# A change to a kernel

A Trainium2 kernel in raw Bass. Each change is traced through the code before it is run; then its result is given, and at the end why.

## The inputs

From the reference program:

~~~python
D_MODEL = 1024
BATCH = 1
SEQ = 256
DEPTH = 2
DN_ALPHA = (2.0 * DEPTH) ** 0.25
DN_BETA = (8.0 * DEPTH) ** -0.25
LN_EPS = 1e-5
NEG_INF = -1e30
D_FF = 256 * ((8 * D_MODEL // 3 + 255) // 256)
MACARON_WEIGHT = 0.5
CONV_CH = D_MODEL
CONV_WIDTH = 31
SSM_D_INNER = D_MODEL
SSM_HEAD_DIM = 64
SSM_HEADS = SSM_D_INNER // SSM_HEAD_DIM
SSM_GROUPS = 4
SSM_HEADS_PER_GROUP = SSM_HEADS // SSM_GROUPS
SSM_STATE = 128
SSM_CONV_WIDTH = 4
SSM_CHUNK = 256
SSM_CONV_DIM = SSM_D_INNER + 2 * SSM_GROUPS * SSM_STATE
NSA_HEAD_DIM = 64
NSA_HEADS = D_MODEL // NSA_HEAD_DIM
NSA_KV_HEADS = 4
NSA_GQA = NSA_HEADS // NSA_KV_HEADS
CMP_LEN = 32
CMP_STRIDE = 16
CMP_HIDDEN = 2 * NSA_HEAD_DIM
SEL_BLOCK = 64
N_SELECT = 16
WINDOW = 512
Q_BLOCK = 64
FORCED_SCORE = 1e4
ROPE_THETA = 10000.0
N_BRANCH = 3
A_IN = 2 * CONV_CH
B_IN = 2 * SSM_D_INNER + 2 * SSM_GROUPS * SSM_STATE + SSM_HEADS
C_IN = NSA_HEADS * NSA_HEAD_DIM + 6 * NSA_KV_HEADS * NSA_HEAD_DIM + 3 * NSA_HEADS
def setup_inputs(seed=0):
    out = dict(first_inputs(seed))
    for name, value in second_inputs(seed + 1).items():
        if name != "x":
            out[name + "_2"] = value
    return out
def setup_inputs(seed=0):
    import zlib
    import numpy as np
    out = dict(_drawn_inputs(seed))
    spreads = {}
    factors = {'ada_b': 8.0,
     'conv_a_b': 8.0,
     'norm_a_g': 8.0,
     'norm_a_b': 8.0,
     'ssm_conv_b': 8.0,
     'ssm_a_log': 2.668,
     'ssm_d': 6.433,
     'ssm_norm_w': 8.0,
     'cmp_pe_k': 8.0,
     'cmp_pe_v': 8.0,
     'cmp_k_w1': 8.0,
     'cmp_k_w2': 8.0,
     'cmp_v_w1': 4.925,
     'cmp_v_w2': 4.173,
     'norm_mix_2': 3.054,
     'att_q_norm_2': 8.0,
     'att_k_norm_2': 8.0,
     'att_sinks_2': 61.792,
     'm_head_norm_2': 7.019}
    for name, (base, spread) in spreads.items():
        noise = np.random.default_rng([zlib.crc32(name.encode()), seed]).standard_normal(out[name].shape)
        drawn = base * np.exp(spread * noise) if base else spread * noise
        out[name] = __import__('jax').numpy.asarray(drawn.astype(out[name].dtype))
    for name, factor in factors.items():
        out[name] = (out[name] * factor).astype(out[name].dtype)
    return out
~~~

## The kernel

This version passes the check below. Parts that the changes do not touch are left out, as marked.

~~~python
from contextlib import ExitStack
import numpy as np
import concourse.bass as bass
from concourse import mybir
F32 = mybir.dt.float32
F32R = mybir.dt.float32r
BF16 = mybir.dt.bfloat16
ALU = mybir.AluOpType
ACT = mybir.ActivationFunctionType
AX = mybir.AxisListType.X
P = 128
S = 256
D = 1024
ND = D // P
DEPTH = 2
RING = 9
# ... lines 17 to 20 left out
NF2 = FF2 // P
# ... lines 22 to 57 left out
E_GATE = 19
E_BR = E_GATE + 16
E_OUT = E_BR + 8
E_FFN = E_OUT + 8
N2 = E_FFN + 2 * NF2
# ... lines 63 to 84 left out
MIX2 = E_BR
def offsets(parts):
    at, out = 0, {}
# ... lines 88 to 96 left out
CON = offsets([("ident", 128), ("mean", 128), ("ones", 128), ("neg", 128), ("tri", 384), ("eps", 1), ("eps2", 1),
# ... lines 98 to 101 left out
def constants():
    f = np.float32
    p = np.arange(P)
    con = np.zeros((P, CON["all"]), f)
    def put(a, off, name, v):
        a[:, off[name]:off[name] + v.shape[1]] = v
    put(con, CON, "ident", np.eye(P, dtype=f))
    put(con, CON, "mean", np.full((P, P), 1.0 / D, f))
    put(con, CON, "ones", np.ones((P, P), f))
    put(con, CON, "neg", np.where(p[None, :] > p[:, None], NEG, 0.0))
    tri = (p[:, None] <= p[None, :]).astype(f)
# ... lines 113 to 119 stand in the diff
    for m in range(P):
        d = m % 64
        rot[m + 32 if d < 32 else m - 32, m] = -1.0 if d < 32 else 1.0
    dup = np.zeros((2, P, P), f)
    for par in range(2):
        for m in range(P):
            dup[par, par * 64 + m % 64, m] = 1.0
    put(con1, CON1, "rot", rot)
    put(con1, CON1, "dup", np.concatenate([dup[0], dup[1]], 1))
    put(con1, CON1, "rdup", np.concatenate([rot @ dup[0], rot @ dup[1]], 1))
    half = 32
# ... lines 131 to 139 left out
    put(con2, CON2, "blk", np.kron(np.eye(2), np.full((64, 64), 1.0 / 64)))
# ... lines 141 to 160 left out
class Modulation:
    def __init__(self, sem):
        self.landed = [sem(f"ada_landed{k}") for k in range(ND)]
        self.used, self.summed, self.columns = sem("ada_used"), sem("ada_summed"), sem("ada_columns")
        self.rows, self.mixed = sem("ada_rows"), sem("ada_mixed")
    def group(self, l, stage, it=0):
        return l * 9 + 2 + 3 * stage + it
    def summed_group(self, l, q, it):
        return l * 6 + 2 + 3 * q + it
class Stream:
    def __init__(self, per_layer, landed, done, base=0):
        self.n, self.landed, self.done, self.base = per_layer, landed, done, base
    def first(self, l):
        return self.base + l * self.n
    def slot(self, l, i):
        return (self.first(l) + i) % RING
    def landed_value(self, l, i, rounds=0):
# ... lines 178 to 183 stand in the diff
    sq=40, var=5, sd=5, sg=8, glu=8, copied=23, aconv=8, xconv=16, xsilu=16, kpe=2, rotp=12, rope=12,
    gelu=1, kc1=1, kcr=1, kc2=1, kcmp=1, vb=1, vbc=1, anrs=8, anorm=8, pv=8, outsg=3, gcopy=24, outm=24, dtexp=1, dtv=1,
    dtt=1, dttc=1, acs=1, acsc=1, xt=4, xdt=4, cb=4, cbm=4, bc=16, ee=16, arg=16, mm=16, yh=16, ysil=8, bnorm=8,
    cs=2, csr=2, cmx=2, cex=2, cp=2, ct=2, ptc=2, sc=16, nmx=16, ex=16, pr=16, tr=16, ptt=16, oc=4, vtt=2)
# ... lines 188 to 194 stand in the diff
    return (DEPTH * SIGNALS1[name] if name in SHARED else 0) + l * SIGNALS2[name] + k
class Buffers:
    pass
def memory(nc, ctx):
    def sb(name, n, dt=F32):
        return ctx.enter_context(nc.sbuf_tensor(name, [P, n], dt))
    def typed_twice(name, n):
        with nc.sbuf_tensor(name, [P, n], F32) as whole:
            pass
        return whole, sb(name + "_parts", n, F32R)
    m = Buffers()
    def tiles(a, n):
# ... lines 207 to 213 left out
    m.h, m.uhi = tiles(h[:], ND), tiles(hparts[:], ND)
    u, ulo = typed_twice("u", ND * S)
    m.u, m.ulo = tiles(u[:], ND), tiles(ulo[:], ND)
# ... lines 217 to 232 left out
    kv, kvr = typed_twice("kv", 2048)
# ... lines 234 to 241 left out
    m.con = sb("con", CON["all"])
    m.con_of = lambda name, n=P, at=0: m.con[:, CON[name] + at:CON[name] + at + n]
# ... lines 244 to 257 left out
    m.uhi_ffn = tiles(acr[:], ND)
    m.sq = tiles(eb[:], ND)
    m.silu = tiles(pt[:, 0:768], 3)
    slots = lambda a, places: [a[:, at:at + S] for at in places]
    HID, HIDHI = (768, 1024, 1360), (1664, 1920, 2256)
    m.hid, m.hidlo, m.hidhi = slots(pt, HID), slots(ptr, HID), slots(ptr, HIDHI)
    m.apad = tiles(ap_[:], ND)
    m.merged = tiles(ap_[:, 0:ND * S], ND)
    m.oT_hi, m.oT_lo = tiles(xp_parts[:, 0:2048], ND), tiles(qr_parts[:], ND)
    m.merged_hi, m.merged_lo = tiles(xp_parts[:, 2048:4096], ND), tiles(xc_parts[:, 0:2048], ND)
    m.ac = tiles(ac[:], ND)
    m.oT = m.ac
    m.xpad = tiles(xp[:], NXB)
    m.xdt = xp[:, 0:2048].rearrange("p (a f) -> p a f", a=2)
    m.yb = tiles(xp[:, 2048:4096], ND)
    m.xc = tiles(xc[:], NXB)
    m.pcmp = cmp_[:, 0:1024].rearrange("p (a h n) -> p a h n", a=2, h=16)
    m.ptc = cmp_[:, 1024:2048].rearrange("p (g t) -> p g t", g=4)
    m.z = tiles(z[:], ND)
# ... lines 277 to 292 left out
    m.nmx = small[:, 436:444].rearrange("p (b r) -> p b r", b=2)
# ... lines 294 to 307 left out
    m.gate2 = tiles(xp[:, 0:4096], 16)
# ... lines 309 to 316 left out
    m.ptt = pt[:].rearrange("p (b k r q) -> p b k r q", b=4, k=2, r=4)
# ... lines 318 to 330 left out
    m.ow = kv[0:4, 0:2048].rearrange("p (k t) -> p k t", k=8)
# ... lines 332 to 340 left out
    m.ps = ctx.enter_context(nc.psum_tensor("ps", [P, 8, 512], F32))
    return m
def chunk_of(m, i):
    at = ((m.first + i) % RING) * 1024
# ... lines 345 to 348 left out
    at = ((m.first + i) % HIGH) * 1024
    return m.high[:, at:at + 1024]
def low_of(m, i):
    at = ((m.first + i) % RING) * 1024
    return m.low[:, at:at + 1024]
def product3(mm, out, m, i, k, xh, xl, start, stop, cols=(0, P), **kw):
    a, b = k * P + cols[0], k * P + cols[1]
    hi, lo = high_of(m, i)[:, a:b], low_of(m, i)[:, a:b]
    mm(out, hi, xh, start=start, stop=False, **kw)
    mm(out, hi, xl, start=False, stop=False, **kw)
    return mm(out, lo, xh, start=False, stop=stop, **kw)
# ... lines 360 to 370 left out
def two(ps, bank, a=0, n=256):
    return ps[:, bank, a:a + 2 * n].rearrange("p (n t) -> p n t", n=2)
def stream_weights(sp, m, source, stream):
# ... lines 374 to 378 left out
    whole = DEPTH * stream.n // RING
# ... lines 380 to 390 left out
        last = mm(m.ps[:, 7, j:j + 1], m.ada_acc[:, j * P:(j + 1) * P], m.con_of("ones", 1), start=True, stop=True)
# ... lines 392 to 401 left out
        last = nc.tensor.transpose(m.ps[:, 3, a * P:(a + 1) * P], m.ada_rows[:, a * P:(a + 1) * P], m.con_of("ident"))
    return last
def tensor1(nc, t, m, sem, stream, ada):
    ps, con = m.ps, m.con_of
    landed, done = stream.landed, stream.done
    mm = nc.tensor.matmul
    def layer(l):
        m.first = stream.first(l)
        at = lambda name, k: l * SIGNALS1[name] + k
        landed_at = lambda i, rounds=0: stream.landed_value(l, i, rounds)
        done_at = lambda i, rounds=0: stream.done_value(l, i, rounds)
# ... lines 413 to 434 left out
        def ffn(q, cb):
# ... lines 436 to 439 left out
            def up(i, f, fk):
                for c in range(2):
                    t.wait_ge(sem["lo"], at("lo", 2 * NF * q + 2 * fk + c + 1))
# ... lines 443 to 446 left out
            def up_first(i):
                t.wait_ge(sem["lo"], at("lo", 2 * NF * q + 2))
                ends = pair_by_tiles(t, mm, m, [ps[:, 4 + 2 * c, c * S:(c + 1) * S] for c in range(2)], (i, i + 1),
                                     m.uhi_ffn, m.ulo, lambda k: t.wait_ge(sem["uhi"], at("uhi", 28 * q + k + 1)),
                                     lambda k: t.wait_ge(sem["ulo"], at("ulo", 28 * q + k + 1)))
                ends[0].then_inc(done, 1)
                ends[1].then_inc(done, 1)
            def down(i, f, fk, last=False):
                t.wait_ge(sem["lo_g"], at("lo_g", q * (NF + FRONT) + fk + 1))
                t.wait_ge(sem["hidlo"], at("hidlo", q * NF + fk + 1))
# ... lines 457 to 478 left out
        for n in range(8):
# ... lines 480 to 483 left out
            if n == 0:
                low_made(C_GLU + 1)
                ends = pair_by_tiles(t, mm, m, [ps[:, unit(3 * c), c * S:(c + 1) * S] for c in range(2)], (C_GLU, C_GLU + 1),
                                     m.uhi, m.ulo, lambda k: t.wait_ge(sem["uhi"], at("uhi", 8 + k + 1)),
                                     lambda k: t.wait_ge(sem["ulo"], at("ulo", 8 + k + 1)))
# ... lines 489 to 493 left out
            if n == 2:
                t.wait_ge(ada.rows, l + 1)
# ... lines 496 to 538 left out
        def project_gate_a(n):
# ... lines 540 to 544 left out
            elif n >= 2:
                t.wait_ge(sem["gcopy"], at("gcopy", n - 1))
# ... lines 547 to 554 left out
        def project_a(n):
            if n == 0:
                t.wait_ge(sem["gcopy"], at("gcopy", 8))
# ... lines 558 to 651 left out
        for a in range(2):
            t.wait_ge(sem["xdt"], at("xdt", 2 * a + 2))
            for h in range(16):
                lo = 64 * (h % 2)
# ... lines 656 to 660 left out
        t.wait_ge(sem["outm"], at("outm", 3))
# ... lines 662 to 677 left out
        for h in range(16):
# ... lines 679 to 683 left out
            if h < 15:
                if r == 0:
                    if g == 0:
                        t.wait_ge(sem["csr"], at("csr", 2))
                    else:
                        t.wait_ge(sem["outm"], at("outm", 4 + g))
                elif r == 1:
                    t.wait_ge(sem["cbm"], at("cbm", g + 1))
                elif r == 2:
                    if g == 0:
                        t.wait_ge(sem["arg"], at("arg", 1))
                    else:
                        t.wait_ge(sem["gcopy"], at("gcopy", 8 + 2 * g))
                else:
                    t.wait_ge(sem["gcopy"], at("gcopy", 9 + 2 * g))
# ... lines 699 to 715 left out
            if h == 15:
                for k in range(2):
                    if k == 0:
                        t.wait_ge(sem["gcopy"], at("gcopy", 15))
# ... lines 720 to 730 left out
        def scores(i):
            g, a, b = i // 4, (i // 2) % 2, i % 2
            kl = P * (a + 1)
            if i >= 2:
                t.wait_ge(sem["ex"], at("ex", i - 1))
            for r in range(4):
                h = 4 * g + r
                lo = 64 * (h % 2)
                last = mm(score_view(ps, i, a)[:, place_of(r)], m.qr[lo:lo + 64, h // 2, a * P:(a + 1) * P],
                          m.kr[lo:lo + 64, b, g, 0:kl], start=True, stop=True)
            last.then_inc(sem["sc"], 1)
        def turn(i):
            a = (i // 2) % 2
            t.wait_ge(sem["pr"], at("pr", i + 1))
            if i >= 1:
                t.wait_ge(sem["ptt"], at("ptt", i))
# ... lines 747 to 750 left out
            last.then_inc(sem["tr"], 1)
        def values(i2):
            g, a = i2 // 2, i2 % 2
            o = ps[:, 0, :].rearrange("p (i t) -> p i t", i=2)
            if a == 0:
                if g >= 1:
                    t.wait_ge(sem["oc"], at("oc", g))
                for i in range(2):
                    mm(o[:, i], m.vb[:, g, i], m.ptc[:, g], start=i == 0, stop=False, skip_group_check=True)
            t.wait_ge(sem["ptt"], at("ptt", 2 * i2 + 2))
            for b in range(2):
                for k in range(a + 1):
                    for par in range(2):
                        last = mm(o[64 * par:64 * par + 64, :, a * P:(a + 1) * P],
                                  m.vt[:, b, k, g * 64:(g + 1) * 64],
                                  m.ptt[:, (2 * i2 + b) % 4, k, 2 * par:2 * par + 2], start=False, stop=a == 1 and b == 1 and k == 1,
                                  skip_group_check=True)
            last.then_inc(sem["pv"], 1)
# ... lines 769 to 778 left out
        def split_output(i, out, xh, xl, ready):
            t.wait_ge(sem["lo_m"], at("lo_m", mix1(i) - FRONT + 1))
            for k in range(ND):
                if ready is not None:
                    t.wait_ge(sem["ulo"], at("ulo", ready(k)))
# ... lines 784 to 788 left out
        t.wait_ge(sem["outm"], at("outm", 8))
        t.wait_ge(sem["gcopy"], at("gcopy", 16))
# ... lines 791 to 797 left out
        for i in range(16):
            if i + 2 < 16:
                scores(i + 2)
            if i == 0:
                t.wait_ge(sem["gcopy"], at("gcopy", 17))
                gate_product(2, 1)
                t.wait_ge(sem["ysil"], at("ysil", 8))
                t.wait_ge(sem["gcopy"], at("gcopy", 18))
            elif i % 2 == 0 and i <= 10:
                t.wait_ge(sem["outm"], at("outm", 8 + i // 2))
                gate_product(2 + i // 2, 1)
            elif i % 2 == 1:
                if i <= 11:
                    t.wait_ge(sem["gcopy"], at("gcopy", 19 + i // 2))
                else:
                    t.wait_ge(sem["outm"], at("outm", 8 + i // 2))
# ... lines 814 to 816 left out
            if i == 14:
                t.wait_ge(sem["ex"], at("ex", 15))
                t.wait_ge(sem["oc"], at("oc", 3))
# ... lines 820 to 825 left out
        t.wait_ge(sem["ex"], at("ex", 16))
# ... lines 827 to 829 left out
        t.wait_ge(sem["oc"], at("oc", 4))
# ... lines 831 to 833 left out
        for n in range(4, 8):
            t.wait_ge(sem["outm"], at("outm", 13 + n))
            split_output(C_PC + n, ps[:, unit(j), 0:S], m.oT_hi, m.oT_lo, (lambda k: 16 + k // 2 + 1) if n == 4 else None)
            j += 1
        for n in range(8):
            if n < 4:
                t.wait_ge(sem["outm"], at("outm", 21 + n))
# ... lines 841 to 856 left out
def scalar1(nc, a, m, sem, stream, ada, par_source, aside, con_source, con_b, next_hi):
    ps, con = m.ps, m.con_of
    landed, done = stream.landed, stream.done
    act = nc.scalar.activation
    def layer(l):
        m.first = stream.first(l)
        at = lambda name, k: l * SIGNALS1[name] + k
        landed_at = lambda i, rounds=0: stream.landed_value(l, i, rounds)
        done_at = lambda i, rounds=0: stream.done_value(l, i, rounds)
        par = lambda name, at=0, n=1: m.par[:, PAR1[name] + at:PAR1[name] + at + n]
        bank = lambda j: 4 + j % 4
        def high(i, rounds=0):
            made = next_hi if i >= N1 and l == DEPTH - 1 else sem["hi"]
            act(high_of(m, i), chunk_of(m, i), ACT.Copy).then_inc(made, 1)
# ... lines 871 to 879 left out
        def whole_h(i):
            for n in range(ND):
                a.wait_ge(sem["whole"], at("whole", 8 * i + n + 1))
                last = act(m.h[:, n], m.h[:, n], ACT.Identity, bias=m.entry[:, 32 * i + 24 + n:32 * i + 25 + n])
            last.then_inc(sem["based"], 1)
        def later_high(i, rounds=0):
            a.wait_ge(landed[stream.slot(l, i)], landed_at(i, rounds))
            a.wait_ge(done, done_at(i - HIGH, rounds))
# ... lines 888 to 894 left out
                a.wait_ge(sem["hid"], at("hid", q * NF + fk + 1))
                act(m.hidhi[f % 3], m.hid[f % 3], ACT.Copy).then_inc(sem["hidhi"], 1)
# ... lines 897 to 1012 left out
            act(m.gate_a[:, n], ps[:, 2 + n % 2, 0:S], ACT.Copy).then_inc(sem["gcopy"], 1)
# ... lines 1014 to 1036 left out
        act(m.gate_a[:], m.gate_a[:], ACT.Sigmoid).then_inc(sem["outsg"], 1)
# ... lines 1038 to 1068 left out
                    ACT.Copy).then_inc(sem["gcopy"], 1)
# ... lines 1070 to 1083 left out
        last.then_inc(sem["outsg"], 1)
        a.wait_ge(sem["var"], at("var", 3))
        act(m.sd, ps[:, 0, 0:S], ACT.Sqrt, bias=con("eps", 1)).then_inc(sem["sd"], 1)
        def exps(i):
            k = (i // 2) % 2
            a.wait_ge(sem["nmx"], at("nmx", i + 1))
            if i >= 2:
                a.wait_ge(sem["tr"], at("tr", i - 1))
            for r in range(4):
                last = act(m.e[:, i % 2, r, 0:P * (k + 1)], score_view(ps, i, k)[:, r], ACT.Exp,
                           bias=m.nmx[:, i % 2, r:r + 1], accum_out=m.sums[:, i % 2, r:r + 1])
            last.then_inc(sem["ex"], 1)
        def turned(i):
            k = (i // 2) % 2
            a.wait_ge(sem["tr"], at("tr", i + 1))
            if i >= 4:
                a.wait_ge(sem["pv"], at("pv", (i - 4) // 2 + 1))
            act(m.ptt[:, i % 4, 0:k + 1].rearrange("p k r q -> p k (r q)"), ps[:, 2:3 + k, :], ACT.Copy)\
                .then_inc(sem["ptt"], 1)
        def heads_out(g):
            a.wait_ge(sem["pv"], at("pv", 2 * g + 2))
            act(m.oT_hi[:, 2 * g:2 * g + 2], two(ps, 0), ACT.Copy).then_inc(sem["uhi"], 1)
            act(m.oT[:, 2 * g:2 * g + 2], two(ps, 0), ACT.Copy).then_inc(sem["oc"], 1)
        def merged_high(n):
            a.wait_ge(sem["outm"], at("outm", 16 + n + 1))
# ... lines 1109 to 1111 left out
            act(m.gate_c[:, n], ps[:, bank_, 0:S], ACT.Copy).then_inc(sem["gcopy"], 1)
# ... lines 1113 to 1133 left out
        act(m.gate_c[:], m.gate_c[:], ACT.Sigmoid).then_inc(sem["outsg"], 1)
# ... lines 1135 to 1160 left out
        last = nc.vector.tensor_scalar(m.ada_acc, m.ada[k], c, None, ALU.mult)
    else:
        last = nc.vector.scalar_tensor_tensor(m.ada_acc, m.ada[k], c, m.ada_acc, ALU.mult, ALU.add)
# ... lines 1164 to 1174 left out
def affine(nc, v, m, i, g, b):
    tt, ts = nc.vector.tensor_tensor, nc.vector.tensor_scalar
# ... lines 1177 to 1187 left out
def vector1(nc, v, m, sem, stream, ada, squared):
    ps, con = m.ps, m.con_of
    landed, done = stream.landed, stream.done
    tt, ts, stt = nc.vector.tensor_tensor, nc.vector.tensor_scalar, nc.vector.scalar_tensor_tensor
    def layer(l):
        m.first = stream.first(l)
        at = lambda name, k: l * SIGNALS1[name] + k
        landed_at = lambda i, rounds=0: stream.landed_value(l, i, rounds)
        done_at = lambda i, rounds=0: stream.done_value(l, i, rounds)
        par = lambda name, at=0, n=1: m.par[:, PAR1[name] + at:PAR1[name] + at + n]
        c1 = lambda name, n=P, at=0: m.conb[:, CON1[name] + at:CON1[name] + at + n]
        bank = lambda j: 4 + j % 4
# ... lines 1200 to 1202 left out
            tt(low_of(m, i), chunk_of(m, i), high_of(m, i), ALU.subtract).then_inc(sem["lo"], 1)
# ... lines 1204 to 1220 left out
                .then_inc(sem["ulo"], 1)
# ... lines 1222 to 1224 left out
                    .then_inc(sem["whole"], 1)
# ... lines 1226 to 1231 left out
        def centre(k, src, bank_, k0, dst=None):
# ... lines 1233 to 1239 left out
        def norm(at, bank_, dst=None):
# ... lines 1241 to 1247 left out
        def ffn(q, cb, keep, next_low):
# ... lines 1249 to 1254 left out
                tt(m.hid[f % 3], ps[:, b, S:2 * S], m.silu[:, f % 3], ALU.mult).then_inc(sem["hid"], 1)
            def hidden_low(f, fk):
                v.wait_ge(sem["hidhi"], at("hidhi", q * NF + fk + 1))
                tt(m.hidlo[f % 3], m.hid[f % 3], m.hidhi[f % 3], ALU.subtract)\
                    .then_inc(sem["hidlo"], 1)
# ... lines 1260 to 1285 left out
            def ready(n):
                if n in (0, 2, 4):
                    v.wait_ge(sem["pairs"], at("pairs", 3 * q + n // 2 + 1))
                elif n == 6:
                    v.wait_ge(done, done_at(cb + 65))
# ... lines 1291 to 1368 left out
        def tap(n, k):
# ... lines 1370 to 1375 left out
            else:
                stt(m.ac[:, n], x, w, sums, ALU.mult, ALU.add).then_inc(sem["aconv"], 1)
# ... lines 1378 to 1419 left out
        ts(m.dtw[:, 4], m.dtw[:, 3], m.aexp[0:16], -1.0, ALU.mult, ALU.mult).then_inc(sem["dtv"], 1)
# ... lines 1421 to 1436 left out
        def add_branch(branch, n, y, chunk):
            g = (m.gate_b, m.gate_c)[branch - 1][:, n]
            if n == 0:
                v.wait_ge(sem["outsg"], at("outsg", 1 + branch))
            v.wait_ge(done, done_at(chunk))
            tt(g, y, g, ALU.mult)
            v.drain()
            tt(m.merged[:, n], m.merged[:, n], g, ALU.add).then_inc(sem["outm"], 1)
        def first_branch(n, chunk, b):
            v.wait_ge(done, done_at(chunk))
            tt(m.merged[:, n], ps[:, b, 0:S], m.gate_a[:, n], ALU.mult).then_inc(sem["outm"], 1)
        v.wait_ge(sem["dtt"], at("dtt", 1))
        nc.vector.tensor_copy(m.dtt, ps[:, bank(j), 0:64]).then_inc(sem["dttc"], 1)
        v.wait_ge(sem["outsg"], at("outsg", 1))
        v.wait_ge(done, done_at(C_PA))
# ... lines 1452 to 1554 left out
        def maxima(i):
            a = (i // 2) % 2
            v.wait_ge(sem["sc"], at("sc", i + 1))
# ... lines 1558 to 1561 left out
            nc.vector.tensor_reduce(m.nmx[:, i % 2], s, AX, ALU.max, negate=True).then_inc(sem["nmx"], 1)
        def weights(i):
            g, a, b = i // 4, (i // 2) % 2, i % 2
            f = m.fac[:, i % 2]
            v.wait_ge(sem["ex"], at("ex", i + 1))
# ... lines 1567 to 1575 left out
            last.then_inc(sem["pr"], 1)
        def heads_low(g):
            v.wait_ge(sem["oc"], at("oc", g + 1))
            pair = slice(2 * g, 2 * g + 2)
            tt(m.oT_lo[:, pair], m.oT[:, pair], m.oT_hi[:, pair], ALU.subtract).then_inc(sem["ulo"], 1)
        def merged_low(n):
            v.wait_ge(sem["uhi"], at("uhi", 20 + n + 1))
            tt(m.merged_lo[:, n], m.merged[:, n], m.merged_hi[:, n], ALU.subtract).then_inc(sem["ulo"], 1)
# ... lines 1584 to 1586 left out
        for n in range(ND):
            stt(m.yb[:, n], m.yb[:, n], par("nw", n), m.rs, ALU.mult, ALU.mult).then_inc(sem["bnorm"], 1)
# ... lines 1589 to 1620 left out
        residual(8, 1, lambda n: ps[:, bank(8 + n), 0:S], lambda n: v.wait_ge(done, done_at(C_WO + n)), lows)
# ... lines 1622 to 1636 left out
    for n in range(ND):
        stt(m.h[:, n], m.h[:, n], m.ln_last[:, n:n + 1], m.rs_h[:], ALU.mult, ALU.mult).then_inc(sem["whole"], 1)
# ... lines 1639 to 1655 left out
        at = lambda name, k: l * SIGNALS1[name] + k
# ... lines 1657 to 1710 left out
def log1p(nc, v, y, z, z2, out, p):
    tt, ts, stt = nc.vector.tensor_tensor, nc.vector.tensor_scalar, nc.vector.scalar_tensor_tensor
# ... lines 1713 to 1729 left out
def tensor2(nc, t, m, sem, stream, pairs, con_b):
    ps, con = m.ps, m.con_of
    landed, done = stream.landed, stream.done
    mm = nc.tensor.matmul
    def layer(l):
        m.first = stream.first(l)
        at = lambda name, k: at2(l, name, k)
        landed_at = lambda i, rounds=0: stream.landed_value(l, i, rounds)
        done_at = lambda i, rounds=0: stream.done_value(l, i, rounds)
# ... lines 1739 to 1753 left out
        def pair(i, j):
# ... lines 1755 to 1758 left out
        ends = pair_by_tiles(t, mm, m, [ps[:, unit(3 * c), c * S:(c + 1) * S] for c in range(2)], (E_Q, E_Q + 1),
                             m.uhi2, m.ulo, lambda k: t.wait_ge(sem["uhi"], at("uhi", k + 1)),
                             lambda k: t.wait_ge(sem["ulo"], at("ulo", k + 1)))
# ... lines 1762 to 1799 left out
        for n in range(3, 5):
            t.wait_ge(sem["hsd"], at("hsd", n - 2))
            j = spread(n, j)
        t.wait_ge(sem["hsd"], at("hsd", 3))
# ... lines 1804 to 1806 left out
        t.wait_ge(sem["hsd"], at("hsd", 4))
# ... lines 1808 to 1813 left out
        for n in range(5):
            if n == 0:
                t.wait_ge(sem["hsd"], at("hsd", 5))
# ... lines 1817 to 1836 left out
        def scores(i):
            g, a = i // 2, i % 2
            if i >= 2:
                t.wait_ge(sem["ex"], at("ex", i - 1))
            for r in range(4):
                lo = 64 * (r % 2)
                last = mm(score_view(ps, i, a)[:, place_of(r)], m.qa[lo:lo + 64, 2 * g + r // 2, a * P:(a + 1) * P],
                          m.ka[lo:lo + 64, g, 0:P * (a + 1)], start=True, stop=True)
            last.then_inc(sem["sc"], 1)
        def turn(i):
            t.wait_ge(sem["pr"], at("pr", i + 1))
            if i >= 1:
                t.wait_ge(sem["ptt"], at("ptt", i))
# ... lines 1850 to 1853 left out
            last.then_inc(sem["tr"], 1)
        def values(i):
            g, a = i // 2, i % 2
            o = ps[:, g, :].rearrange("p (i t) -> p i t", i=2)
            t.wait_ge(sem["ptt"], at("ptt", i + 1))
            for k in range(a + 1):
                for q in range(2):
                    last = mm(o[64 * q:64 * q + 64, :, a * P:(a + 1) * P], m.va[:, k, g * 64:(g + 1) * 64],
                              m.ptt[:, i, k, 2 * q:2 * q + 2], start=a == 0, stop=a == 1 and k == 1,
                              skip_group_check=True)
            last.then_inc(sem["pv"], 1)
        def gates_beside(k, bank):
            t.wait_ge(sem["gcopy"], at("gcopy", k - 1 if k < 4 else k))
# ... lines 1867 to 1878 left out
        t.wait_ge(sem["gcopy"], at("gcopy", 3))
# ... lines 1880 to 1885 left out
        t.wait_ge(sem["gcopy"], at("gcopy", 6))
        values(2)
        def head_row(h):
            return m.con[0:4, CON["ident"] + h:CON["ident"] + h + 1].to_broadcast([4, P])
        def scale_side(h):
            lo = 64 * (h % 2)
            if h < 2:
                t.wait_ge(sem["ex"], at("ex", 3 + h))
            else:
                t.wait_ge(sem["qkm"], at("qkm", h - 1))
            q, k = m.qm[lo:lo + 64, h // 2], m.km[lo:lo + 64, h // 2]
# ... lines 1897 to 1900 left out
            mm(ps[:, unit(2 * h + 1), 0:S], head_row(h), m.ow[:, 5], start=True, stop=True).then_inc(sem["bc"], 1)
# ... lines 1902 to 1920 left out
        def spread_factors():
            t.wait_ge(sem["rows"], at("rows", 2))
            for h in range(4):
                last = mm(ps[:, 1 + h // 2, (h % 2) * S:(h % 2 + 1) * S], head_row(h), m.ow[:, 1], start=True, stop=True)
                if h % 2 == 1:
                    last.then_inc(sem["bc"], 1)
        def branch(k4):
# ... lines 1928 to 1932 left out
            else:
                t.wait_ge(sem["outm"], at("outm", k4 - 3))
            t.wait_ge(sem["lo"], at("lo", k4 + 1))
            xh, xl = ((m.att_hi, m.att_lo), (m.hm_hi, m.hm_lo))[b]
            for c in range(2):
                for k in range(4):
                    if q == 0 and c == 0 and k % 2 == 0:
                        t.wait_ge(sem["ulo"], at("ulo", 8 + 2 * b + k // 2 + 1))
                    last = product3(mm, ps[:, unit(k4), c * S:(c + 1) * S], m, E_BR + k4, 4 * c + k, xh[:, k], xl[:, k],
# ... lines 1942 to 1946 left out
        t.wait_ge(sem["ptt"], at("ptt", 4))
        gate_pair(6, 2)
        t.wait_ge(sem["oc"], at("oc", 2))
# ... lines 1950 to 1954 left out
        t.wait_ge(sem["gcopy"], at("gcopy", 8))
        head_out(2)
        branch(0)
        head_out(3)
        denominators()
        branch(1)
        square_sums()
        branch(2)
        spread_factors()
        for k4 in range(3, 8):
            branch(k4)
# ... lines 1966 to 1979 stand in the diff
        for b in range(4):
            mm(ps[:, b, :], m.zero[:, 0:P], m.zero[:], start=True, stop=False, skip_group_check=True)
        def up(i, f, fk):
            t.wait_ge(sem["lo"], at("lo", 16 + fk + 1))
            for k in range(ND):
                last = product3(mm, ps[:, 4 + f % 3, 0:S], m, i, k, m.uhi_ffn[:, k], m.ulo[:, k],
                                start=k == 0, stop=k == ND - 1)
            last.then_inc(done, 1)
        def down(i, f, fk, last=False):
            t.wait_ge(sem["lo_g"], at("lo_g", MIX2 + fk + 1))
            t.wait_ge(sem["hidlo"], at("hidlo", fk + 1))
            for n in range(ND):
                x = product3(mm, ps[:, n // 2, (n % 2) * S:(n % 2 + 1) * S], m, i, n, m.hidhi[f % 3],
                             m.hidlo[f % 3], start=False, stop=last, skip_group_check=True)
# ... lines 1994 to 1996 left out
        t.wait_ge(sem["lo"], at("lo", 18))
        ends = pair_by_tiles(t, mm, m, [ps[:, 4 + c, 0:S] for c in range(2)], (E_FFN, E_FFN + 1), m.uhi_ffn, m.ulo,
                             lambda k: t.wait_ge(sem["uhi"], at("uhi", 16 + k + 1)),
                             lambda k: t.wait_ge(sem["ulo"], at("ulo", 16 + k + 1)))
# ... lines 2001 to 2007 left out
        for f in range(29, NF2):
# ... lines 2009 to 2013 left out
def scalar2(nc, a, m, sem, stream, whole):
    ps, con = m.ps, m.con_of
    landed, done = stream.landed, stream.done
    act = nc.scalar.activation
    def layer(l):
        m.first = stream.first(l)
        at = lambda name, k: at2(l, name, k)
        landed_at = lambda i, rounds=0: stream.landed_value(l, i, rounds)
        done_at = lambda i, rounds=0: stream.done_value(l, i, rounds)
        par = lambda name, at=0, n=1: m.par2[:, l * PAR2["all"] + PAR2[name] + at:l * PAR2["all"] + PAR2[name] + at + n]
        bank = lambda j: 4 + j % 4
        def high(i):
            act(high_of(m, i), chunk_of(m, i), ACT.Copy).then_inc(sem["hi"], 1)
        def later_high(i, rounds=0):
            a.wait_ge(landed[stream.slot(l, i)], landed_at(i, rounds))
            a.wait_ge(done, done_at(i - HIGH, rounds))
            high(i)
        def rms():
            for n in range(ND):
                if l == 0:
                    a.wait_ge(whole, DEPTH * SIGNALS1["whole"] + n + 1)
                    act(m.sq[:, n], m.h[:, n], ACT.Square, bias=m.ln_last[:, 8 + n:9 + n]).then_inc(sem["usq"], 1)
                    continue
                if n % 2 == 0:
                    a.wait_ge(sem["xres"], at("xres", n // 2 - 3))
                act(m.sq[:, n], m.h[:, n], ACT.Square).then_inc(sem["usq"], 1)
            a.wait_ge(sem["uvar"], at("uvar", 1))
            act(m.sd, ps[:, 0, 0:S], ACT.Sqrt, bias=con("eps2", 1)).then_inc(sem["usd"], 1)
        def high_u(i, dst):
            for n in range(ND):
                a.wait_ge(sem["umod"], at("umod", 8 * i + n + 1))
                act(dst[:, n], m.u[:, n], ACT.Copy).then_inc(sem["uhi"], 1)
# ... lines 2046 to 2049 left out
        def queries(q, first, banks):
            if len(banks) == 2:
                later_high(first + 3)
            a.wait_ge(done, done_at(first + len(banks) - 1))
            for c, b in enumerate(banks):
                src = ps[:, b, c * S:(c + 1) * S]
                act(m.qk_raw[q + c], src, ACT.Copy)
# ... lines 2057 to 2060 left out
        a.wait_ge(done, done_at(E_IF))
        act(m.ow[:, 0], ps[0:4, bank(1), 0:S], ACT.Identity, bias=par("ib")[0:4])
        act(m.ow[:, 1], ps[32:36, bank(1), 0:S], ACT.Identity, bias=par("fb")[32:36]).then_inc(copied, 1)
        later_high(E_IF + 3)
        a.drain()
        act(m.ow[:, 2], m.ow[:, 1], ACT.Abs)
        a.drain()
        act(m.ow[:, 3], m.ow[:, 2], ACT.Exp, scale=-1.0).then_inc(sem["fexp"], 1)
# ... lines 2069 to 2071 left out
        a.wait_ge(done, done_at(E_V))
        act(m.va_t, ps[:, bank(j), 0:S], ACT.Copy).then_inc(copied, 1)
        later_high(E_V + 3)
        j += 1
        def value_copy(q, j):
            later_high(E_VM + 2 * q + 3)
            a.wait_ge(done, done_at(E_VM + 2 * q + 1))
            act(m.vm_t[:, q], two(ps, bank(j)), ACT.Copy).then_inc(copied, 1)
            later_high(E_VM + 2 * q + 4)
        def root(n, j):
            a.wait_ge(sem["hvar"], at("hvar", n + 1))
            act(m.hsq[n], ps[:, bank(j), 0:S], ACT.Sqrt, bias=con("eps2", 1)).then_inc(sem["hsd"], 1)
        def pair_copy(i, dst, b):
            later_high(i + 3)
            a.wait_ge(done, done_at(i + 1))
            act(dst, two(ps, b), ACT.Copy).then_inc(copied, 1)
# ... lines 2088 to 2096 left out
        def output_gate(q, b):
            later_high(E_OM + 2 * q + 3)
            a.wait_ge(done, done_at(E_OM + 2 * q + 1))
            act(m.om[:, 2 * q:2 * q + 2], two(ps, b), ACT.Sigmoid).then_inc(copied, 1)
            later_high(E_OM + 2 * q + 4)
        output_gate(0, bank(14))
        a.wait_ge(sem["vtt"], at("vtt", 1))
        act(m.va, two(ps, 0, 0, P), ACT.Copy)
        for q in range(2):
            last = act(m.vm[:, :, q * S:(q + 1) * S], two(ps, 2 + q), ACT.Copy)
        last.then_inc(sem["vtc"], 1)
        output_gate(1, 1)
        def gate_copy(k, bank_):
# ... lines 2110 to 2116 stand in the diff
        a.wait_ge(sem["dup"], at("dup", 1))
        act(m.ka, two(ps, bank(20)), ACT.Copy).then_inc(sem["dupc"], 1)
        def exps(i):
            a.wait_ge(sem["nmx"], at("nmx", i + 1))
            if i >= 2:
                a.wait_ge(sem["tr"], at("tr", i - 1))
            for r in range(4):
                act(m.e[:, i % 2, r, 0:P * (i % 2 + 1)], score_view(ps, i, i % 2)[:, r], ACT.Exp,
                    bias=m.nmx[:, i % 2, r:r + 1], accum_out=m.sums[:, i % 2, r:r + 1])
            act(m.esink[:, i % 2], m.esink[:, i % 2], ACT.Exp).then_inc(sem["ex"], 1)
        def turned(i):
            a.wait_ge(sem["tr"], at("tr", i + 1))
            k = i % 2
            act(m.ptt[:, i, 0:k + 1].rearrange("p k r q -> p k (r q)"), ps[:, 2:3 + k, :], ACT.Copy)\
                .then_inc(sem["ptt"], 1)
        def heads_out(g):
            a.wait_ge(sem["pv"], at("pv", 2 * g + 2))
            act(m.att_hi[:, 2 * g:2 * g + 2], two(ps, g), ACT.Copy).then_inc(sem["uhi"], 1)
            act(m.att[:, 2 * g:2 * g + 2], two(ps, g), ACT.Copy).then_inc(sem["oc"], 1)
# ... lines 2136 to 2154 left out
        for h in range(4):
            if h == 0:
                a.wait_ge(sem["mt"], at("mt", 1))
                act(m.ow[:, 4], m.ow[:, 6], ACT.Exp)
# ... lines 2159 to 2162 left out
            elif h < 3:
                gate_copy(5 + h, 1 + h)
            if h >= 1:
                square_head(h - 1)
            if h == 1:
                later_high(E_BR)
            elif h == 2:
                later_high(E_BR + 1)
                later_high(E_BR + 2)
        square_head(3)
        later_high(E_BR + 3)
# ... lines 2174 to 2182 stand in the diff
        later_high(E_BR + 5)
        for q in range(2):
            pair_high("hm", q, m.hm_hi[:, 2 * q:2 * q + 2], m.hm[:, 2 * q:2 * q + 2])
        later_high(E_BR + 6)
        later_high(E_BR + 7)
        for q in range(4):
            pair_high("outm", 4 + q, m.uhi_ffn[:, 2 * q:2 * q + 2], m.merged[:, 2 * q:2 * q + 2])
            if q < 2:
                later_high(E_OUT + q)
        for i in range(2, 8):
            later_high(E_OUT + i)
        for q in range(4):
            if 1 <= q < 3:
                later_high(E_FFN + q - 1)
            a.wait_ge(sem["xres"], at("xres", q + 1))
# ... lines 2198 to 2200 left out
        act(m.sd, ps[:, 0, 0:S], ACT.Sqrt, bias=con("eps2", 1)).then_inc(sem["usd"], 1)
        later_high(E_FFN + 2)
        high_u(1, m.uhi_ffn)
        def relu(i, f, rounds=0):
            a.wait_ge(done, done_at(i, rounds))
            act(m.silu[:, f % 3], ps[:, 4 + f % 3, 0:S], ACT.Relu).then_inc(sem["relu"], 1)
        def hidden_high(f, fk):
            a.wait_ge(sem["hid"], at("hid", fk + 1))
            act(m.hidhi[f % 3], m.hid[f % 3], ACT.Copy).then_inc(sem["hidhi"], 1)
        def step(i, f, fk, rounds=0):
            relu(i, f, rounds)
# ... lines 2212 to 2214 left out
        relu(E_FFN, 0)
# ... lines 2216 to 2222 left out
        relu(E_FFN + 61, 31)
# ... lines 2224 to 2229 left out
def vector2(nc, v, m, sem, stream, pairs, con_b):
    ps, con = m.ps, m.con_of
    landed, done = stream.landed, stream.done
    tt, ts, stt = nc.vector.tensor_tensor, nc.vector.tensor_scalar, nc.vector.scalar_tensor_tensor
    def layer(l):
        m.first = stream.first(l)
        at = lambda name, k: at2(l, name, k)
        landed_at = lambda i, rounds=0: stream.landed_value(l, i, rounds)
        done_at = lambda i, rounds=0: stream.done_value(l, i, rounds)
        par = lambda name, at=0, n=1: m.par2[:, l * PAR2["all"] + PAR2[name] + at:l * PAR2["all"] + PAR2[name] + at + n]
        c2 = lambda name, n=P, at=0: m.conb[:, CON2[name] + at:CON2[name] + at + n]
        bank = lambda j: 4 + j % 4
        def rms(k, gain, uhi):
            v.wait_ge(sem["usd"], at("usd", k + 1))
            nc.vector.reciprocal(m.rs, m.sd)
            v.drain()
            for n in range(ND):
                stt(m.u[:, n], m.h[:, n], par(gain, n), m.rs, ALU.mult, ALU.mult).then_inc(sem["umod"], 1)
# ... lines 2248 to 2250 left out
        def low_u(k, n, uhi):
            v.wait_ge(sem["uhi"], at("uhi", 16 * k + n + 1))
            tt(m.ulo[:, n], m.u[:, n], uhi[:, n], ALU.subtract).then_inc(sem["ulo"], 1)
        rms(0, "nmix", m.uhi2)
        w = lambda k: m.ow[:, k]
        v.wait_ge(sem["fexp"], at("fexp", 1))
        log1p(nc, v, w(3), w(2), w(4), w(5), w(6))
        ts(w(1), w(1), 0.0, None, ALU.min)
# ... lines 2259 to 2270 left out
        for n in range(5):
            v.wait_ge(sem["hsd"], at("hsd", n + 1))
            nc.vector.reciprocal(m.hsq[n], m.hsq[n])
            v.drain()
            stt(m.qk_raw[n], m.qk_raw[n], par("qn" if n < 4 else "kn"), m.hsq[n], ALU.mult, ALU.mult)\
# ... lines 2276 to 2290 left out
        def maxima(i):
            g, a = i // 2, i % 2
            mx, sink = m.mx[:, i % 2], par("sink", 4 * g, 4)
            v.wait_ge(sem["sc"], at("sc", i + 1))
# ... lines 2295 to 2304 left out
            ts(m.nmx[:, i % 2], mx, -1.0, None, ALU.mult)
            tt(m.esink[:, i % 2], sink, mx, ALU.subtract)
            v.drain()
            v.nop().then_inc(sem["nmx"], 1)
        def weights(i):
            f = m.fac[:, i % 2]
            v.wait_ge(sem["ex"], at("ex", i + 1))
            tt(f, m.sums[:, i % 2], m.esink[:, i % 2], ALU.add)
            v.drain()
            nc.vector.reciprocal(f, f)
            v.drain()
            for r in range(4):
                p = m.e[:, i % 2, r, 0:P * (i % 2 + 1)]
                last = ts(p, p, f[:, r:r + 1], None, ALU.mult)
            last.then_inc(sem["pr"], 1)
# ... lines 2320 to 2325 left out
        def scaled(h):
            v.wait_ge(sem["hsq"], at("hsq", h + 1))
            stt(m.hm[:, h], ps[:, h, 0:S], par("hn", h), m.om[:, h], ALU.mult, ALU.mult).then_inc(sem["scaled"], 1)
        def low_out(i):
            v.wait_ge(sem["hi"], at("hi", i + 1))
            tt(low_of(m, i), chunk_of(m, i), high_of(m, i), ALU.subtract).then_inc(sem["lo"], 1)
        def pair_low(k, dst, src, hi):
            v.wait_ge(sem["uhi"], at("uhi", 8 + k + 1))
            tt(dst, src, hi, ALU.subtract).then_inc(sem["ulo"], 1)
        def att_low(g):
            v.wait_ge(sem["oc"], at("oc", g + 1))
            pair = slice(2 * g, 2 * g + 2)
            pair_low(g, m.att_lo[:, pair], m.att[:, pair], m.att_hi[:, pair])
        for h in range(4):
# ... lines 2340 to 2343 left out
            ts(m.ee[:, h % 2, 0:S], ps[:, b, 0:S], m.rt[:, 0, h:h + 1], 0.0, ALU.add, ALU.min)
            ts(m.ee[:, h % 2, S:S + P], ps[:, b, P:S], m.rt[:, 1, h:h + 1], 0.0, ALU.add, ALU.min)\
                .then_inc(sem["arg"], 1)
            v.drain()
            v.wait_ge(sem["ee"], at("ee", h + 1))
            tt(m.mm2[:, h], m.ee[:, h % 2], m.qkm[:, h % 2], ALU.mult).then_inc(sem["mm"], 1)
            if h >= 1:
                scaled(h - 1)
            if h == 1:
                att_low(0)
                att_low(1)
                low_out(E_BR)
            elif h == 2:
# ... lines 2357 to 2408 stand in the diff
            tt(low_of(m, i), chunk_of(m, i), high_of(m, i), ALU.subtract).then_inc(sem["lo"], 1)
        for q in range(4):
            if q < 2:
                low_out(E_OUT + 3 + 2 * q)
                low_out(E_OUT + 4 + 2 * q)
            elif q == 2:
                low_out(E_OUT + 7)
            else:
# ... lines 2417 to 2423 stand in the diff
        def hidden(f, fk):
            v.wait_ge(sem["relu"], at("relu", fk + 1))
            tt(m.hid[f % 3], m.silu[:, f % 3], m.silu[:, f % 3], ALU.mult).then_inc(sem["hid"], 1)
        def hidden_low(f, fk):
            v.wait_ge(sem["hidhi"], at("hidhi", fk + 1))
            tt(m.hidlo[f % 3], m.hid[f % 3], m.hidhi[f % 3], ALU.subtract)\
                .then_inc(sem["hidlo"], 1)
        def step(f, fk):
            hidden(f, fk)
            hidden_low(f, fk)
            if not isinstance(fk, int) or fk < 30:
# ... lines 2435 to 2439 left out
        for f in range(28, NF2):
            step(f, f)
        for q in range(4):
            if q < 3:
                v.wait_ge(pairs, DEPTH * SIGNALS1["pairs"] + 3 * l + q + 1)
            else:
                v.wait_ge(done, done_at(E_FFN + 63))
            tt(m.h[:, 2 * q:2 * q + 2], two(ps, q), m.h[:, 2 * q:2 * q + 2], ALU.add).then_inc(sem["xres"], 1)
# ... lines 2448 to 2452 left out
        at = lambda name, k: at2(l, name, k)
# ... lines 2454 to 2470 left out
def build(nc, x, c, con, con1, con2, stream1, ada_w, stream2, par1, par2, aside, out):
    with ExitStack() as ctx:
        m = memory(nc, ctx)
        sem = lambda name: ctx.enter_context(nc.semaphore(name))
        sem1 = {name: sem("a_" + name) for name in SIGNALS1}
        first = Stream(N1, [sem(f"landed{s}") for s in range(RING)], sem("done"))
# ... lines 2477 to 2482 left out
        def _(sp):
# ... lines 2484 to 2491 left out
            for q in range(4):
                sp.wait_ge(sem2["xres"], (DEPTH - 1) * SIGNALS2["xres"] + 5 + q)
# ... lines 2494 to 2503 left out
        def _(a):
# ... lines 2505 to 2507 left out
            scalar2(nc, a, m, sem2, second, sem1["whole"])
# ... lines 2509 to 2571 left out
        def put(name, v):
            p[0:v.shape[0], PAR1[name]:PAR1[name] + v.shape[1]] = v
# ... lines 2574 to 2619 left out
        def put(name, v):
            p[0:v.shape[0], PAR2[name]:PAR2[name] + v.shape[1]] = v
# ... lines 2622 to 2637 left out
    con, con1, con2 = constants()
# ... lines 2639 to 2653 left out
~~~

## The check

Each version is built for the chip and then run in the instruction-level simulator with its race detector on. The run must end, and the outputs must be finite and agree with the reference within bounds. A version can fail by a data race, a semaphore race, a deadlock, NaN or inf, wrong values, a read of memory that it has not written, or a refusal by the build. The simulator fills memory that was never written with NaN and refuses most reads of bytes that still belong to an earlier tile.

## Change 1, to the kernel above

~~~diff
--- before.py
+++ after.py
@@ -113,7 +113,7 @@
     tri3 = np.concatenate([tri, np.ones((P, P), f), tri], 1)
     put(con, CON, "tri", tri3)
     put(con, CON, "eps", np.full((P, 1), 1e-5, f))
-    put(con, CON, "eps2", np.full((P, 1), 1e-6, f))
+    put(con, CON, "eps2", np.full((P, 1), EPS2, f))
     put(con, CON, "valid", (p[:, None] >= 31).astype(f))
     con1 = np.zeros((P, CON1["all"]), f)
     rot = np.zeros((P, P), f)
@@ -178,6 +178,7 @@
         return 16 * ((self.first(l) + i) // RING + 1 + rounds)
     def done_value(self, l, i, rounds=0):
         return self.first(l) + i + 1 + RING + rounds * RING
+EPS2 = 1e-6
 SIGNALS1 = dict(
     layer_done=1, par=16, umod=24, uhi=36, ulo=36, hi=6 * NF + MIX1, lo=4 * NF, lo_m=MIX1 - FRONT, lo_g=2 * NF + FRONT,
     aside=16, back=16, whole=24, based=3, pairs=6, silu=2 * NF, hid=2 * NF, hidhi=2 * NF, hidlo=2 * NF, resid=24, mu=4, cent=32,
@@ -188,7 +189,7 @@
 SIGNALS2 = dict(
     usq=16, uvar=2, usd=2, copied=11, hsq=4, hvar=7, hsd=6, qn=5, rotp=5, rope=5, dup=1,
     dupc=1, fexp=1, mt=1, rt=1, mtc=1, qk=4, qkm=4, bc=6, rows=2, arg=4, ee=4, mm=4, num=4, absd=1, scaled=4, hm=2,
-    sc=4, nmx=4, ex=4, pr=4, tr=4, ptt=4, pv=4, oc=2, gcopy=8, outsg=1, outm=8, relu=NF2, hid=NF2, hidhi=NF2, hidlo=NF2, xres=8,
+    sc=4, nmx=4, ex=4, pr=4, tr=4, ptt=4, pv=4, oc=2, gcopy=8, outm=8, relu=NF2, hid=NF2, hidhi=NF2, hidlo=NF2, xres=8,
     umod=16, uhi=24, ulo=24, hi=2 * NF2 + E_FFN, lo=NF2 + E_FFN - E_BR, lo_g=NF2 + MIX2, vtt=1, vtc=1)
 SHARED = ("umod", "uhi", "ulo", "copied", "arg", "ee", "mm", "sc", "ex", "pr", "vtt")
 def at2(l, name, k):
@@ -1966,14 +1967,24 @@
         j = 8
         for q in range(4):
             t.wait_ge(sem["outm"], at("outm", 5 + q))
-            for c in range(2):
-                t.wait_ge(sem["lo"], at("lo", 8 + 2 * q + c + 1))
-                for k in range(ND):
+            def out_part(c, tiles, whole):
+                for k in tiles:
                     if q == 0 and c == 0 and k % 2 == 0:
                         t.wait_ge(sem["ulo"], at("ulo", 12 + k // 2 + 1))
                     last = product3(mm, ps[:, unit(j), c * S:(c + 1) * S], m, E_OUT + 2 * q + c, k, m.uhi_ffn[:, k], m.ulo[:, k],
-                                    start=k == 0, stop=k == ND - 1)
-                last.then_inc(done, 1)
+                                    start=k == 0 and (whole or c == 0), stop=k == ND - 1, skip_group_check=not whole)
+                return last
+            if q == 0:
+                for tiles in (range(4), range(4, 6), range(6, ND)):
+                    for c in range(2):
+                        t.wait_ge(sem["lo"], at("lo", 8 + c + 1))
+                        last = out_part(c, tiles, False)
+                        if tiles[-1] == ND - 1:
+                            last.then_inc(done, 1)
+            else:
+                for c in range(2):
+                    t.wait_ge(sem["lo"], at("lo", 8 + 2 * q + c + 1))
+                    out_part(c, range(ND), True).then_inc(done, 1)
             j += 1
         rms(1)
         t.wait_ge(sem["usd"], at("usd", 2))
@@ -2110,7 +2121,7 @@
             if k < 7 and k != 1:
                 later_high(E_GATE + 2 * k + 3)
             a.wait_ge(done, done_at(E_GATE + 2 * k + 1))
-            act(m.gate2[:, 2 * k:2 * k + 2], two(ps, bank_), ACT.Copy).then_inc(sem["gcopy"], 1)
+            act(m.gate2[:, 2 * k:2 * k + 2], two(ps, bank_), ACT.Tanh, scale=0.5).then_inc(sem["gcopy"], 1)
             if k < 6:
                 later_high(E_GATE + 2 * k + 4)
         gate_copy(0, 0)
@@ -2174,9 +2185,8 @@
         a.wait_ge(sem["hvar"], at("hvar", 6))
         act(m.ow[:, 0], ps[0:4, 0, 0:S], ACT.Abs).then_inc(sem["absd"], 1)
         later_high(E_BR + 4)
-        act(m.gate2[:], m.gate2[:], ACT.Sigmoid).then_inc(sem["outsg"], 1)
         a.wait_ge(sem["rows"], at("rows", 1))
-        act(m.ow[:, 1], m.ow[:, 1], ACT.Sqrt, bias=m.con[0:4, CON["eps2"]:CON["eps2"] + 1]).then_inc(sem["hsd"], 1)
+        act(m.ow[:, 1], m.ow[:, 1], ACT.Sqrt).then_inc(sem["hsd"], 1)
         def pair_high(signal, k, dst, src):
             a.wait_ge(sem[signal], at(signal, k + 1))
             act(dst, src, ACT.Copy).then_inc(sem["uhi"], 1)
@@ -2357,52 +2367,50 @@
                 low_out(E_BR + 1)
         low_out(E_BR + 2)
         scaled(3)
-        recip, factor = m.ow[:, 0], m.ow[:, 1]
+        def gated(b, q):
+            v.wait_ge(done, done_at(E_BR + 4 * b + q))
+            y, g, out = two(ps, bank(12 + 4 * b + q)), m.gate2[:, 8 * b + 2 * q:8 * b + 2 * q + 2], m.merged[:, 2 * q:2 * q + 2]
+            if b == 0:
+                last = stt(out, g, 1.0, y, ALU.add, ALU.mult)
+            else:
+                stt(g, g, 1.0, y, ALU.add, ALU.mult)
+                v.drain()
+                last = tt(out, out, g, ALU.add)
+            last.then_inc(sem["outm"], 1)
+        v.wait_ge(sem["gcopy"], at("gcopy", 8))
+        gated(0, 0)
+        floor, factor = m.ow[:, 0], m.ow[:, 1]
         v.wait_ge(sem["absd"], at("absd", 1))
-        tt(recip, recip, m.ow[:, 4], ALU.max)
+        stt(floor, floor, 1e-15, m.ow[:, 4], ALU.max, ALU.max)
         v.drain()
-        nc.vector.reciprocal(recip, recip)
+        ts(floor, floor, 1e18, EPS2 ** 0.5, ALU.min, ALU.mult)
         v.drain()
+        tt(floor, floor, floor, ALU.mult)
         low_out(E_BR + 3)
         v.wait_ge(sem["hvar"], at("hvar", 7))
-        stt(factor, ps[0:4, 3, S:2 * S], 1.0 / P, recip, ALU.mult, ALU.mult)
-        v.drain()
-        tt(factor, factor, recip, ALU.mult).then_inc(sem["rows"], 1)
+        stt(factor, ps[0:4, 3, S:2 * S], 1.0 / P, floor, ALU.mult, ALU.add).then_inc(sem["rows"], 1)
+        gated(0, 1)
         v.wait_ge(sem["hsd"], at("hsd", 6))
-        nc.vector.reciprocal(factor, factor)
-        v.drain()
-        tt(factor, factor, recip, ALU.mult).then_inc(sem["rows"], 1)
+        nc.vector.reciprocal(factor, factor).then_inc(sem["rows"], 1)
+        low_out(E_BR + 4)
         for q in range(2):
             v.wait_ge(sem["bc"], at("bc", 5 + q))
             pair = m.hm[:, 2 * q:2 * q + 2]
             tt(pair, pair, two(ps, 1 + q), ALU.mult).then_inc(sem["hm"], 1)
-        low_out(E_BR + 4)
+        gated(0, 2)
         for q in range(2):
             pair = slice(2 * q, 2 * q + 2)
             pair_low(2 + q, m.hm_lo[:, pair], m.hm[:, pair], m.hm_hi[:, pair])
-        j = 12
-        for b in range(2):
-            for q in range(4):
-                if b == 0 and q == 0:
-                    v.wait_ge(sem["outsg"], at("outsg", 1))
-                v.wait_ge(done, done_at(E_BR + 4 * b + q))
-                y, g, out = two(ps, bank(j)), m.gate2[:, 8 * b + 2 * q:8 * b + 2 * q + 2], m.merged[:, 2 * q:2 * q + 2]
-                if b == 0:
-                    last = tt(out, y, g, ALU.mult)
-                else:
-                    tt(g, y, g, ALU.mult)
-                    v.drain()
-                    last = tt(out, out, g, ALU.add)
-                last.then_inc(sem["outm"], 1)
-                if b == 0:
-                    if q in (0, 2):
-                        low_out(E_BR + 5 + q // 2)
-                else:
-                    if q < 3:
-                        low_out(E_BR + 7 + q)
-                    pair = slice(2 * q, 2 * q + 2)
-                    pair_low(4 + q, m.ulo[:, pair], m.merged[:, pair], m.uhi_ffn[:, pair])
-                j += 1
+        low_out(E_BR + 5)
+        gated(0, 3)
+        low_out(E_BR + 6)
+        for q in range(4):
+            gated(1, q)
+            pair = slice(2 * q, 2 * q + 2)
+            if q < 3:
+                low_out(E_BR + 7 + q)
+            pair_low(4 + q, m.ulo[:, pair], m.merged[:, pair], m.uhi_ffn[:, pair])
+        j = 20
         low_out(E_OUT + 2)
         def low(i, count):
             v.wait_ge(sem["hi"], at("hi", E_FFN + count))
@@ -2417,7 +2425,7 @@
                 low(E_FFN, 1)
                 low(E_FFN + 1, 2)
             v.wait_ge(done, done_at(E_OUT + 2 * q + 1))
-            tt(m.h[:, 2 * q:2 * q + 2], two(ps, bank(j)), m.h[:, 2 * q:2 * q + 2], ALU.add)\
+            stt(m.h[:, 2 * q:2 * q + 2], two(ps, bank(j)), 0.5, m.h[:, 2 * q:2 * q + 2], ALU.mult, ALU.add)\
                 .then_inc(sem["xres"], 1)
             j += 1
         rms(1, "nffn", m.uhi_ffn)
~~~

### Trace

1. Hunks in order.
- Constants: "eps2" takes `EPS2`, defined at module level as 1e-6, so the value is unchanged.
- SIGNALS2 loses `outsg`.
- tensor2: the output product for q=0 is split into tile groups (0-3, 4-5, 6-7), interleaved over c, in one PSUM bank. Touches `ulo`, `lo`, `done`.
- scalar2 `gate_copy`: Copy becomes Tanh with scale 0.5 into `m.gate2`.
- scalar2: the Sigmoid over `gate2` and its `outsg` increment go, and the Sqrt on `m.ow[:, 1]` loses its bias.
- vector2: `gated(b, q)` replaces the branch loop and is spread earlier. The factor arithmetic on `m.ow[:, 0]` and `m.ow[:, 1]` is rewritten, and `low_out` calls move.
- vector2 residual: `stt` with 0.5.

2. Is the gate algebra the same? sigmoid(x) = 0.5(1 + tanh(x/2)). `stt(out, g, 1.0, y, ALU.add, ALU.mult)` gives (tanh+1)·y, twice the old product, in both branches. The output product is linear, and the residual multiplies by 0.5. Values agree. `y` is the only PSUM input, so the Vector operand rule holds; shapes are [P, 2, 256] on all three.

3. Is the factor the same? Old: r = 1/max(|n|, ow4), result r/sqrt(var·r² + eps) = 1/sqrt(var + eps·max²). New: floor = (min(max, 1e18)·1e-3)², factor = ps/P + floor, Sqrt, reciprocal. These agree except at extremes. The smallest square is (1e-18)² = 1e-36, still normal in fp32, and the largest is 1e30. No overflow.

4. Does removing `outsg` strand a wait? The printed vector wait `v.wait_ge(sem["outsg"], at("outsg", 1))` goes with it, and is replaced by `v.wait_ge(sem["gcopy"], at("gcopy", 8))`. The eight Tanh copies increment `gcopy` on completion, so the value 8 covers all of `gate2`. No other printed phase-2 wait uses the name.

5. PSUM accumulation for q=0. First trip: c=0, k=0 has `start=k == 0 and (whole or c == 0)` true, clearing the bits of the whole bank. c=0 runs k=0..3. Then c=1, k=0 starts false on columns 256-511, where the bits are clear, so it overwrites. Groups (4,5) and (6,7) accumulate. The Trainium skill names this idiom, one `first_mm` per bank with disjoint columns, as working. The bank is released by `outm` 5, which is `gated(1, 0)`. `done` rises for c=0 and then c=1 in the last group, so its count is intact.

6. Could the interleave deadlock? PE needs `lo` 9 and `ulo` 13, 14, then `lo` 10, then `ulo` 15, 16. Vector runs gated(1,0), low_out(E_BR+7), pair_low(4), then gated(1,1), low_out(E_OUT) (`lo` 9), pair_low(5), then gated(1,2), low_out(E_OUT+1) (`lo` 10). The gated waits need only branches 4..7, which PE issued earlier. ACT reaches later_high(E_OUT+1) in its q=1 trip. Nothing waits back on `done` of E_OUT before `ulo` 16. No cycle.

7. Deadlock among the moved `gated` calls. gated(0,0) waits on branch(0). scaled(3) already waited for `hsq` 4, which presumably follows head_out(3), issued after branch(0) on PE. gated(0,1) waits on branch(1), which stands before square_sums on PE and needs `lo` 2, made in the h loop. `rows` 2 follows it, and spread_factors comes after branch(2), which needs `lo` 3, made before. gated(0,2) waits on branch(2), before the spread that gives `bc` 5 and 6. gated(0,3) needs branch(3), with `lo` 4 from low_out(E_BR+3). branch(4) needs hm lows, made before gated(0,3). The `low_out` order stays +3, +4, +5, +6, +7, then E_OUT, so the `hi` and `lo` counts match. `outm` order is still 1..4, then 5..8.

8. Does the earlier write of `m.merged` hit live data? It is `ap_[:, 0:ND * S]`. Any other phase-2 views of that buffer would be in lines left out, so this cannot be decided here.

9. Same-engine dependences in the factor block:
- `stt(floor, floor, 1e-15, m.ow[:, 4], ...)`, then `v.drain()`.
- `ts(floor, floor, 1e18, EPS2 ** 0.5, ...)`, then `v.drain()`.
- `tt(floor, floor, floor, ALU.mult)`, with no drain and no increment.
- `low_out(E_BR + 3)`: waits `hi`, one subtract, increments `lo`.
- `v.wait_ge(sem["hvar"], at("hvar", 7))`.
- `stt(factor, ps[0:4, 3, S:2 * S], 1.0 / P, floor, ALU.mult, ALU.add)`, which reads `floor`.
The removed code had `reciprocal(recip, recip)` with `v.drain()` after it, before the same `low_out`. That drain now stands before the new `tt`.

10. Does anything order the square with its reader? The square signals nothing. `hi` comes from ACT's copy of a weight chunk, gated by `landed` and `done`. `hvar` 7 comes from PE's square_sums, issued before branch(2); the `lo` 4 that low_out(E_BR+3) raises is first needed by branch(3), later on PE. So neither wait descends from the square's completion. Only the intervening subtract stands between.

11. Is an intervening instruction enough? The Trainium skill's Vector engine page says the per-op DRAIN does not make a same-engine read-after-write safe. It also reports that one intervening op removed the stale read in its measurement. That is an observation on silicon, not an ordering edge. A detector working from drains and semaphores sees a write of `m.ow[:, 0]` and a read with nothing ordering them. Printed dependent Vector pairs, such as the `add_branch` pair and `weights`, put a drain between.

12. The other dependences. `factor` goes to ACT through `rows` 1 and returns by `hsd` 6; the reciprocal increments `rows` 2 itself. gated(1,q) drains between `g` and `out`, and that drain also covers the earlier `out`. `pair_low(4 + q)` waits on `uhi`, which ACT raises after `outm`. `m.hm` from scaled(3) is drained before its multiply. All close.

13. Legality: Tanh with scale and Sqrt without bias are plain ACTIVATE forms; Abs and Exp already run without bias. Nothing is refused.

14. Weighing: numerics, counts, PSUM flags and queue order all hold. The one open fault is the undrained square of `floor`, read by the next-but-one Vector instruction; it stands on every schedule. Possible unseen aliases of `ap_` add a little risk of the same class. The forecast is a data race on `m.ow[:, 0]`, with some chance that the intervening subtract is accepted as enough.

Verdict before the run: it fails with a data race (chance of passing: 27 in 100).

### Result

The version failed with a data race.

~~~text
RaceCondition: Single-core race (core 0)
READ(kv) without proper synchronization with prior op WRITE(kv) which is DVE instruction #2420, but this READ is only synchronized with DVE instructions through #2419.
Prior Instruction I-23057 : DVE TensorTensor out=[dt.float32@kv_set:[[2048, 4], [1, 256]]] in=[dt.float32@kv_set:[[2048, 4], [1, 256]], dt.float32@kv_set:[[2048, 4], [1, 256]]] op=AluOpType.mult 
Current Instruction I-23061 : DVE TensorScalarPtr wait:S[b_hvar]>=7 out=[dt.float32@kv_set+256:[[2048, 4], [1, 256]]] in=[dt.float32@ps_set+1792:[[4096, 4], [1, 256]], 0.0078125, dt.float32@kv_set:[[2048, 4], [1, 256]]] op0=AluOpType.mult reverse0=False op1=AluOpType.add reverse1=False apply_transpose=False is_tensor_scalar_addr=False is_scalar_tensor_tensor=True is_tensor_tensor_scan=False negate_second_output=False  update:S[b_rows]++1
~~~

## Trying a fix

Steps 9 to 11 found it: instruction #2420, I-23057, is the `floor` square; I-23061 is the `factor` `stt`, which reads `kv` at offset 0 behind `b_hvar` >= 7, synchronized only through #2419. The repair is a drain between square and reader.

~~~diff
--- before.py
+++ after.py
@@ -2387,4 +2387,5 @@
         v.drain()
         tt(floor, floor, floor, ALU.mult)
+        v.drain()
         low_out(E_BR + 3)
         v.wait_ge(sem["hvar"], at("hvar", 7))
~~~

The drain completes the square before `low_out(E_BR + 3)` and the `factor` `stt`, so the reported read is ordered. It changes no semaphore count, memory size or value. The other new dependent Vector pairs printed have a drain or a semaphore chain. The remaining risk lies behind the first fault: the earlier writes of `m.merged` and the interleaved accumulation. That risk is small beside the direct cure. Chance of passing: 86 in 100.

The patched version passed the check.

The run confirms that the race is gone and that nothing else in the version fails the check; the patched version was not run on a chip. The patch cures the fault. A drain anywhere between the square and the `stt` would order the pair. No part of the change is undone, and no run tested its other hunks alone.

## Why change 1 failed

The deciding rule is the race check's, as the message shows it for this pair: Vector issue order, even with an instruction between, does not order the read after the write. Before the change, the drain after `reciprocal(recip, recip)` protected the reader; the change put its last write to `m.ow[:, 0]` after that drain.

On a chip, harm is unlikely. The Vector page reports that one intervening DVE op removed the stale reads it measured, and a subtract stands here. That measurement did not use these operands, and this version was not run there.

The trace in hindsight. The forecast before the first run was right, and steps 9 to 11 decided it. Step 7 rested on a guess where it says `hsq` 4 "presumably follows head_out(3)", and step 10 on the left-out body of `square_sums` for "`hvar` 7 comes from PE's square_sums". Step 8 left the aliases of `ap_` open. The patched version passed with the earlier `gated` calls in place, so in the simulator those aliases, the split PSUM group and the moved calls raise nothing.

To carry over. When a Vector computation is rewritten around existing `v.drain()` calls, recheck that a drain or awaited increment still stands between each new write and its Vector reader. An unrelated instruction in between does not satisfy this race check.
